# A change to a kernel

A Trainium2 kernel in raw Bass. Each change is traced through the code before it is run; then its result is given, and at the end why.

## The inputs

From the reference program:

~~~python
D_MODEL = 1024
BATCH = 1
SEQ = 512
DEPTH = 1
CHUNK = 64
D_MIX = D_MODEL
HEAD_DIM = 64
D_CONV = D_MIX // 2
D_SPATIAL = D_MIX - D_CONV
N_CONV_GROUPS = D_CONV // HEAD_DIM
N_SP_HEADS = D_SPATIAL // HEAD_DIM
N_MIX_HEADS = N_CONV_GROUPS + N_SP_HEADS
CONV_WIDTH = 3
SP_BLOCK = 128
D_IN = 3 * D_CONV + 2 * D_SPATIAL
N_EXPERTS = 16
N_EXPERT_GROUPS = 4
EXPERTS_PER_GROUP = N_EXPERTS // N_EXPERT_GROUPS
TOP_K = 2
D_EXPERT = D_MODEL // 2
N_ADA = 6
EPS = 1e-6
kernel_name = "hybrid_conv_gmlp_grouped_moe_adaln"
_drawn_inputs = setup_inputs
def setup_inputs(seed: int = 0) -> dict:
    key = jax.random.key(seed)
    ks = jax.random.split(key, 20)
    f32 = jnp.float32
    nrm = lambda k, shape, s: jax.random.normal(k, shape, f32) * s
    return {
        "x": nrm(ks[0], (BATCH, SEQ, D_MODEL), 1.0),
        "c": nrm(ks[1], (BATCH, D_MODEL), 1.0),
        "w_ada": nrm(ks[2], (DEPTH, D_MODEL, N_ADA * D_MODEL), 0.2 * D_MODEL ** -0.5),
        "b_ada": nrm(ks[3], (DEPTH, N_ADA * D_MODEL), 0.02),
        "norm1_g": 1.0 + nrm(ks[4], (DEPTH, D_MODEL), 0.02),
        "norm2_g": 1.0 + nrm(ks[5], (DEPTH, D_MODEL), 0.02),
        "w_in": nrm(ks[6], (DEPTH, D_MODEL, D_IN), D_MODEL ** -0.5),
        "conv_w": nrm(ks[7], (DEPTH, CONV_WIDTH, D_CONV), CONV_WIDTH ** -0.5),
        "conv_b": nrm(ks[8], (DEPTH, D_CONV), 0.02),
        "sp_norm_g": 1.0 + nrm(ks[9], (DEPTH, D_SPATIAL), 0.02),
        "sp_w": nrm(ks[10], (DEPTH, N_SP_HEADS, SP_BLOCK, SP_BLOCK), SP_BLOCK ** -0.5),
        "sp_b": 1.0 + nrm(ks[11], (DEPTH, N_SP_HEADS, SP_BLOCK), 0.02),
        "mix_out_g": 1.0 + nrm(ks[12], (DEPTH, D_MIX), 0.02),
        "w_out": nrm(ks[13], (DEPTH, D_MIX, D_MODEL), D_MIX ** -0.5),
        "router_w": nrm(ks[14], (D_MODEL, N_EXPERTS), D_MODEL ** -0.5),
        "router_b": nrm(ks[15], (N_EXPERTS,), 0.01),
        "exp_w_gate": nrm(ks[16], (DEPTH, N_EXPERTS, D_MODEL, D_EXPERT), D_MODEL ** -0.5),
        "exp_w_up": nrm(ks[17], (DEPTH, N_EXPERTS, D_MODEL, D_EXPERT), D_MODEL ** -0.5),
        "exp_w_down": nrm(ks[18], (DEPTH, N_EXPERTS, D_EXPERT, D_MODEL), D_EXPERT ** -0.5),
        "final_g": 1.0 + nrm(ks[19], (D_MODEL,), 0.02),
    }
def setup_inputs(seed=0):
    import zlib
    import numpy as np
    out = dict(_drawn_inputs(seed))
    spreads = {}
    factors = {'norm1_g': 8.0,
     'norm2_g': 7.048,
     'conv_b': 64.0,
     'sp_norm_g': 8.0,
     'sp_b': 8.0,
     'mix_out_g': 8.0,
     'router_b': 4.941,
     'final_g': 7.967}
    for name, (base, spread) in spreads.items():
        noise = np.random.default_rng([zlib.crc32(name.encode()), seed]).standard_normal(out[name].shape)
        drawn = base * np.exp(spread * noise) if base else spread * noise
        out[name] = __import__('jax').numpy.asarray(drawn.astype(out[name].dtype))
    for name, factor in factors.items():
        out[name] = (out[name] * factor).astype(out[name].dtype)
    return out
~~~

## The kernel

This version passes the check below. Parts that the changes do not touch are left out, as marked.

~~~python
from contextlib import ExitStack
import concourse.bass as bass
from concourse import mybir
ALU = mybir.AluOpType
ACT = mybir.ActivationFunctionType
F32 = mybir.dt.float32
F32R = mybir.dt.float32r
F16 = mybir.dt.float16
I32 = mybir.dt.int32
AX = mybir.AxisListType
P = 128
BANK = 512
EPS = 1e-6
BIG = 1e30
def trunk_kernel(nc, x, c, w_ada, b_ada, norm1_g, norm2_g, w_in, conv_w, conv_b, sp_norm_g, sp_w,
                 sp_b, mix_out_g, w_out, router_w, router_b, exp_w_gate, exp_w_up, exp_w_down,
                 final_g, out):
    _, SEQ, D = x.shape
    E = router_w.shape[1]
    F = exp_w_gate.shape[3]
    T = SEQ // P
    CAP_TILES = SEQ // P
    K = D // P
    KF = F // P
    DC = conv_b.shape[1]
    DS = sp_norm_g.shape[1]
    H = sp_w.shape[1]
    HD = DS // H
    CT = DC // P
    G = 4
    assert SEQ == BANK and F == BANK and DC == BANK and DS == BANK and K == 8 and T == 4 and E == 16
    UNIT = 2048
    RING = 12
    PIECE = UNIT // 2
    SLOTS = 4
    CHUNK_COLS = [4, 3, 1, 2, 0]
    ada_units = {0: 0, 1: 16, 2: 26}
    chunk_units = [8, 10, 12, 14, 24, 34, 36]
    W_OUT_HALF = [1, 0]
    FIRST_MOE_UNIT = 38
    FIRST_MOE_PIECE = 28
    STEP_UNITS, STEP_PIECES = 6, 12
    def on_pool(n):
        return n % 3 == 2
    def pool_count(n):
        return sum(on_pool(m) for m in range(n))
    def dve_count(n):
        return sum(not on_pool(m) for m in range(n))
    POOL_STEP, DVE_STEP = pool_count(12), dve_count(12)
    POOL_0, DVE_0 = FIRST_MOE_PIECE + pool_count(8), dve_count(8)
    BASE = -(-nc.sbuf_base // 32) * 32
    KB = 1024
    RING_AT = BASE
    SPLIT_AT = RING_AT + RING * UNIT * 4
    X_AT = SPLIT_AT + SLOTS * 2 * PIECE * 4
    HT_AT = X_AT + T * D * 4
    A_AT = HT_AT + 32 * KB
    B_AT, C_AT = A_AT + 8 * KB, A_AT + 16 * KB
    S_AT = A_AT + 24 * KB
    CONST_AT = S_AT + 6 * KB
    def at(name, offset, shape, dt):
        return nc.alloc_sbuf_tensor_at(name, shape, dt, offset=offset)
# ... lines 63 to 68 left out
    v_tok = at("v_tok", A_AT, [P, T, DS], F32)
    w_s = at("w_s", B_AT, [P, H, P], F32)
    u_tok = at("u_tok", B_AT, [P, T, DS], F32)
    diag1 = at("diag1", A_AT, [P, T, P], F32)
    square1 = at("square1", A_AT + 4 * KB, [P, D], F32)
    vrows = at("vrows", C_AT, [P, P], F32)
    ada0 = at("ada0", C_AT + 512, [P, BANK], F32)
    colrows = at("colrows", C_AT + 4 * KB, [16, P], F32)
    y_conv = at("y_conv", A_AT, [P, CT, SEQ], F32)
    z = at("z", C_AT, [P, CT, SEQ], F32)
    y_sq = at("y_sq", C_AT, [P, CT, SEQ], F32)
    conv_std = at("conv_std", B_AT + 4 * KB, [P, SEQ], F32)
    conv_r = at("conv_r", B_AT + 6 * KB, [P, SEQ], F32)
    ones_row = at("ones_row", B_AT, [P, P], F32)
    colrows2 = at("colrows2", B_AT + 1 * KB, [16, P], F32)
    g2_b = at("g2_b", C_AT, [P, D], F32)
    g1_b = at("g1_b", C_AT + 4 * KB, [P, D], F32)
    scale2_b = at("scale2_b", A_AT, [P, D], F32)
    shift2_b = at("shift2_b", A_AT + 4 * KB, [P, D], F32)
    h2_tok = at("h2_tok", B_AT, [P, 2, D], F32)
    wsT = at("wsT", S_AT, [P, H, P], F32)
    spg_b = at("spg_b", S_AT + 4 * KB, [P, DS], F32)
    ada1 = at("ada1", S_AT, [P, BANK], F32)
    ada2 = at("ada2", S_AT + 2 * KB, [P, BANK], F32)
    n2_row = at("n2_row", S_AT + 4 * KB, [P, BANK], F32)
    diag2 = at("diag2", S_AT, [P, T, P], F32)
# ... lines 95 to 108 left out
    def keep_late(name, cols, dt, parts=P):
        t = at(name, late[0], [parts, cols], dt)
        late[0] += -(-cols * (2 if dt == F16 else 4) // 32) * 32
        return t
# ... lines 113 to 140 left out
    def keep(name, cols):
        t = at(name, o[0], [P, cols], F32)
        o[0] += -(-cols * 4 // 32) * 32
        return t
    ident = keep("ident", P)
# ... lines 146 to 149 left out
    mod2 = keep("mod2", 16)
    st = keep("st", 96)
    assert o[0] <= nc.sbuf_usable_end, (o[0], nc.sbuf_usable_end)
    C_COL, N1_COL, N2_COL, MIX_COL, CW_COL, CB_COL, SPB_COL, NV = 0, 8, 16, 24, 32, 44, 48, 56
    ss1, r1, ssv, rv = st[:, 0:4], st[:, 4:8], st[:, 8:12], st[:, 12:16]
    ssp, rsp = st[:, 16:48], st[:, 48:80]
    ss2, r2, epsc = st[:, 80:84], st[:, 84:88], st[:, 88:89]
    with ExitStack() as ctx:
        bank = ctx.enter_context(nc.psum_tensor("bank", [P, 8, BANK], F32))
        def sem(name):
            return ctx.enter_context(nc.semaphore(name))
        h2_dram = nc.dram_tensor("h2_dram", [SEQ, D], F32).ap()
        y_dram = nc.dram_tensor("y_dram", [E * P, D], F32).ap()
        landed = [sem(f"unit_landed{s}") for s in range(RING)]
        x_in = [sem(f"x_in{t}") for t in range(T)]
        vec_in, ws_in, spg_in, n2_in, rw_in, rb_in, fin_in = map(sem, (
            "vectors_in", "w_s_in", "sp_gain_in", "norm2_row_in", "router_w_in", "router_b_in", "final_gain_in"))
        ada_b_in = [sem(f"ada_bias_in{q}") for q in range(3)]
        hi_ready, lo_pool, lo_dve, piece_used, ada_used = map(sem, (
            "hi_ready", "lo_by_pool", "lo_by_dve", "piece_used", "ada_unit_used"))
        step, pool_step = sem("dve_step"), sem("pool_step")
        consts, s_eps, s_ho, s_hones, s_expT, s_expand, s_ones, s_late = map(sem, (
            "identity_ready", "eps_ready", "head_ones_set", "head_ones_ready", "expand_turned", "expand_ready",
            "ones_row_ready", "late_constants"))
        s_vT, s_vcols, s_silu_c, s_ws_masked, s_wsT, s_wsT_sb = map(sem, (
            "vectors_turned", "vectors_ready", "silu_c_ready", "w_s_masked", "w_s_turned", "w_s_ready"))
        s_sq1, s_std1, s_diag1, s_xT, s_ada_row, s_colrows, s_cols, s_mod1 = map(sem, (
            "x_squares", "x_rms", "diag1_ready", "x_turned", "ada0_row_ready", "colrows_in", "columns_turned", "mod1_ready"))
        s_modded, s_hT = sem("h_modulated"), sem("h_split")
        s_chunk = sem("chunk_bank_done")
        s_gelu, s_vsq, s_vstd, s_vn, s_c, s_mixed, s_gated = map(sem, (
            "gelu_done", "v_squares", "v_rms", "v_normed", "c_ready", "v_mixed", "sp_gated"))
        s_z, s_spsq, s_spred, s_spstd, s_spn = map(sem, ("ch_ready", "sp_squares", "sp_sums", "sp_rms", "sp_normed"))
        s_y, s_ysq, s_nsum, s_nstd, s_rc, s_exp = map(sem, (
            "conv_y_ready", "conv_squares", "conv_sums", "conv_rms", "conv_r_ready", "conv_r_spread"))
        s_spT, s_sphi, s_yT = map(sem, ("sp_turned", "sp_hi_ready", "y_split"))
        s_adaq, s_bc, s_bcev, s_col2, s_cols2, s_mod2 = map(sem, (
            "ada_rows_ready", "row_spread", "row_kept", "colrows2_in", "columns2_turned", "mod2_ready"))
        s_x1, s_sq2, s_std2, s_diag2, s_x2T, s_h2T, s_lgT, s_lgTs, s_lg, s_exp2 = map(sem, (
            "x1_ready", "x1_squares", "x1_rms", "diag2_ready", "x1_turned", "h2T_ready", "logits_done", "logits_kept",
            "logits_turned", "router_exp"))
        s_h2a, s_h2b = sem("h2_scaled"), sem("h2_shifted")
        s_h2st = [sem("h2_stored0"), sem("h2_stored1")]
        s_mask, s_rank, s_oh, s_idx, s_tok, s_route = map(sem, (
            "mask_ready", "rank_done", "onehot_ready", "tokens_found", "tok_of_ready", "routing_done"))
        gathered = [sem("tokens_gathered0"), sem("tokens_gathered1")]
        s_xrTh, s_xThi, s_xTlo, s_silu, s_act, s_fT, s_fThi, s_fTlo, s_yev = map(sem, (
            "tokens_turned", "xT_hi_ready", "xT_lo_ready", "silu_done", "act_ready", "act_turned", "fT_hi_ready",
            "fT_lo_ready", "outputs_kept"))
# ... lines 199 to 204 left out
        def rt(n):
            return routing[:, n, :]
        def bank_k(b):
            return bank[:, b, :].rearrange("p (k n) -> p k n", n=P)
        row_f, over_f = routing[:, 23, 0:2 * T], routing[:, 24, :]
        def wait_bank(eng, n, b):
            if b < 3:
                eng.wait_ge(s_chunk, 3 * n + b + 1)
            else:
                eng.wait_ge(piece_used, 4 * n + 4)
# ... lines 215 to 217 left out
        def rows_of(w, e):
            return w[0, e].rearrange("(k p) n -> p k n", p=P)
        def ada_third(u):
            return next((q for q in range(3) if ada_units[q] <= u < ada_units[q] + K), None)
        def chunk_unit(p):
            return chunk_units[p // 4] + (p % 4) // 2
        def moe_piece(h, n):
            return FIRST_MOE_PIECE + 8 + STEP_PIECES * h + n
        def moe_unit(p):
            return FIRST_MOE_UNIT + (p - FIRST_MOE_PIECE) // 2
        def raw_of(p):
            u = chunk_unit(p) if p < FIRST_MOE_PIECE else moe_unit(p)
            return ring[:, u % RING, (p % 2) * PIECE:(p % 2 + 1) * PIECE]
        OV_TILES = CAP_TILES - 1
        OV_PE, OV_DVE = 6, 9 + 2 * T
        def overflow(eng, tile, skip, before=None, expert=None):
# ... lines 234 to 252 left out
        def _(sp):
            def freed(u):
                q = ada_third(u)
                if q is not None:
                    sp.wait_ge(ada_used, 8 * q + u - ada_units[q] + 1)
                elif u < FIRST_MOE_UNIT:
                    first = next(n for n in range(7) if chunk_units[n] <= u < chunk_units[n] + 2)
                    sp.wait_ge(lo_pool, 4 * first + 2 * (u - chunk_units[first]) + 2)
                else:
                    n = 2 * (u - FIRST_MOE_UNIT) + 2
                    sp.wait_ge(lo_pool, FIRST_MOE_PIECE + pool_count(n))
                    sp.wait_ge(lo_dve, dve_count(n))
            def load(u, src, k):
                sp.dma_start(slot_view(u, k), src).then_inc(landed[u % RING], 16)
            def slot_view(u, k):
                return ring[:, u % RING, :].rearrange("p (k n) -> p k n", k=k)
            def vec(row, n, src):
                sp.dma_start(vrows[row:row + n, :], src).then_inc(vec_in, 16)
            vec(C_COL, K, c.rearrange("b (k p) -> (b k) p", p=P))
            vec(N1_COL, K, norm1_g.rearrange("b (k p) -> (b k) p", p=P))
# ... lines 273 to 294 left out
            def expert_unit(u, n, e):
                if n < 4:
                    w = exp_w_gate if n < 2 else exp_w_up
                    load(u, rows_of(w, e)[:, 4 * (n % 2):4 * (n % 2) + 4, :], 4)
                else:
                    load(u, rows_of(exp_w_down, e - 1)[:, 2 * (n - 4):2 * (n - 4) + 2, :], 2)
# ... lines 301 to 304 left out
            def keep_y(e, parity, count):
                sp.wait_ge(s_yev, count)
                sp.dma_start(y_rows_dram[e, 0:P, :], y_rows[:, parity, :]).then_inc(y_stored[parity], 16)
            def load_step(i, h, store=True):
                for n in range(STEP_UNITS):
                    sp.wait_ge(piece_used, i * (2 * STEP_PIECES) + (moe_piece(h, 2 * n + 1) + 1))
                    expert_unit(54 + 6 * h + n, n, i * 2 + (3 + h))
                    if n == 3 and store:
                        keep_y(i * 2 + (h - 1), (h + 1) % 2, i * 4 + 2 * h)
# ... lines 314 to 325 left out
            def ov_tokens():
                sp.wait_ge(lo_pool, POOL_0 + 15 * POOL_STEP + pool_count(4))
                sp.wait_ge(lo_dve, DVE_0 + 15 * DVE_STEP + dve_count(4))
                sp.dma_start(ov_h2[:], h2_dram.rearrange("(t p) d -> p t d", p=P)).then_inc(ov_h2_in, 16)
            def ov_weights(e):
                sp.wait_ge(ov_pe, e * (OV_TILES * OV_PE))
                for n, w in enumerate((exp_w_gate, exp_w_up, exp_w_down)):
                    src = w[0, bass.ds(e, 1)].rearrange("a (k p) n -> p (a k) n", p=P)
                    sp.dma_start(ov_w[:, n, :].rearrange("p (k n) -> p k n", n=w.shape[3]), src).then_inc(ov_in, 16)
            overflow(sp, None, (ov_in, 48), ov_tokens, ov_weights)
            sp.wait_ge(ov_over, 1)
# ... lines 337 to 344 left out
        def _(pool):
            nc.gpsimd.memset(ident[:], 0.0).then_inc(pool_step, 1)
            pool.wait_ge(pool_step, 1)
            nc.gpsimd.affine_select(out=ident[:], in_=ident[:], compare_op=ALU.not_equal, fill=1.0,
                                    base=0, pattern=[[-1, P]], channel_multiplier=1).then_inc(consts, 1)
            def low(p, ready):
                pool.wait_ge(hi_ready, ready)
                nc.gpsimd.tensor_tensor(w_lo[:, p % SLOTS, :], raw_of(p), w_hi[:, p % SLOTS, :].bitcast(F32),
                                        ALU.subtract).then_inc(lo_pool, 1)
            def gather(e, parity, count, before=None):
                nc.gpsimd.tensor_copy(tok_now[:, parity:parity + 1], tok_of[:, bass.ds(e, 1)]).then_inc(pool_step, 1)
                pool.wait_ge(pool_step, count + 2)
                if before:
                    before()
                pool.indirect_dma_start(x_rows[:, parity, :], None, h2_dram,
                                        bass.IndirectOffsetOnAxis(ap=tok_now[:, parity:parity + 1], axis=0))\
                    .then_inc(gathered[parity], 16)
# ... lines 362 to 364 left out
            nc.gpsimd.iota(slot_iota[:], pattern=[[1, P]], base=0, channel_multiplier=0,
                           allow_small_or_imprecise_dtypes=True).then_inc(s_late, 1)
            nc.gpsimd.iota(tok_id[:], pattern=[[P, T]], base=0, channel_multiplier=1,
                           allow_small_or_imprecise_dtypes=True).then_inc(s_late, 1)
            nc.gpsimd.memset(ones16[:], 1.0).then_inc(s_late, 1)
            pool.wait_ge(s_late, 3)
# ... lines 371 to 386 left out
            gather(2, 0, 2)
            def pool_step_of(i, h, fetch=True):
                def low_of(n):
                    low(moe_piece(h, n), i * 24 + (moe_piece(h, n) + 1))
                if fetch:
                    pool.wait_ge(s_xrTh, i * 4 + (2 * h + 4))
                    gather(i * 2 + (3 + h), (1 + h) % 2, i * 2 + (3 + h), lambda: low_of(2))
                else:
                    low_of(2)
                for n in range(3, STEP_PIECES):
                    if on_pool(n):
                        low_of(n)
# ... lines 399 to 416 left out
        def _(act_e):
            def bias_rows(dst, q):
                for j in range(4):
                    col = q * UNIT + j * BANK
                    act_e.dma_start(dst[32 * j:32 * j + 1, :], b_ada[0:1, col:col + BANK]).then_inc(ada_b_in[q], 16)
            bias_rows(ada0, 0)
            for t in range(T):
                act_e.dma_start(xs[:, t, :], x[0, t * P:(t + 1) * P, :]).then_inc(x_in[t], 16)
                if t == 1:
                    act_e.dma_start(w_s[:], sp_w[0].rearrange("h i j -> i h j")).then_inc(ws_in, 16)
            act_e.dma_start(spg_b[:], sp_norm_g.broadcast_to([P, DS])).then_inc(spg_in, 16)
            act_e.wait_ge(s_vcols, 1)
            nc.scalar.activation(vcols[:, 0:K], vcols[:, 0:K], ACT.Silu).then_inc(s_silu_c, 1)
            act_e.wait_ge(s_eps, 1)
            for t in range(T):
                act_e.wait_ge(x_in[t], 16)
                nc.scalar.activation(square1[:], xs[:, t, :], ACT.Square, accum_out=ss1[:, t:t + 1]).then_inc(s_sq1, 1)
                act_e.wait_ge(s_sq1, t + 1)
            nc.scalar.activation(ss1, ss1, ACT.Sqrt, bias=epsc, scale=1.0 / D).then_inc(s_std1, 1)
            act_e.wait_ge(s_ada_row, 4)
            for j in range(4):
                act_e.dma_start(colrows[4 * j:4 * j + 4, :], ada0[32 * j:32 * j + 1, :]).then_inc(s_colrows, 16)
            def high(p, u, i=0):
                if p % 2 == 0:
                    act_e.wait_ge(landed[u % RING], i * 16 + 16 * (u // RING + 1))
                if not (isinstance(i, int) and p < SLOTS):
                    act_e.wait_ge(piece_used, i * 24 + (p - SLOTS + 1))
                nc.scalar.activation(w_hi[:, p % SLOTS, :], raw_of(p), ACT.Copy).then_inc(hi_ready, 1)
            def high1(p):
                high(p, chunk_unit(p) if p < FIRST_MOE_PIECE else moe_unit(p))
            act_e.wait_ge(s_mod1, 2)
            for k in range(K):
                act_e.wait_ge(s_xT, k + 1)
                nc.scalar.activation(bank[:, k, :], bank[:, k, :], ACT.Identity, bias=mod1[:, k:k + 1],
                                     scale=mod1[:, 8 + k:9 + k]).then_inc(s_modded, 1)
# ... lines 452 to 463 left out
            act_e.wait_ge(s_vsq, 4)
            nc.scalar.activation(ssv, ssv, ACT.Sqrt, bias=epsc, scale=1.0 / DS).then_inc(s_vstd, 1)
            for p in range(12, 16):
                high1(p)
# ... lines 468 to 478 left out
            act_e.wait_ge(s_spred, T)
            nc.scalar.activation(ssp, ssp, ACT.Sqrt, bias=epsc, scale=1.0 / HD).then_inc(s_spstd, 1)
            for p in range(16, 20):
                high1(p)
# ... lines 483 to 487 left out
                nc.scalar.activation(hT_hi[:, 4 + m, :], bank[:, m, :], ACT.Copy,
                                     scale=vcols[:, MIX_COL + 4 + m:MIX_COL + 5 + m]).then_inc(s_sphi, 1)
            for p in range(20, 24):
                high1(p)
            act_e.wait_ge(s_nsum, 1)
            nc.scalar.activation(conv_std[:], bank[:, 6, :], ACT.Sqrt, bias=epsc, scale=1.0 / HD).then_inc(s_nstd, 1)
            act_e.wait_ge(s_adaq, 10)
            for j in range(2):
                act_e.dma_start(colrows2[4 * j:4 * j + 4, :], ada1[64 + 32 * j:65 + 32 * j, :]).then_inc(s_col2, 16)
                act_e.dma_start(colrows2[8 + 4 * j:12 + 4 * j, :], ada2[32 * j:32 * j + 1, :]).then_inc(s_col2, 16)
            for n, dst in enumerate((g1_b, scale2_b, g2_b, shift2_b)):
                for half in range(2):
                    act_e.wait_ge(s_bc, 2 * n + half + 1)
                    nc.scalar.activation(dst[:, half * BANK:(half + 1) * BANK], bank[:, (2 * n + half) % 4, :],
                                         ACT.Copy).then_inc(s_bcev, 1)
                if n == 1:
                    high1(24)
# ... lines 505 to 509 left out
            for t in range(T):
                act_e.wait_ge(s_x1, T + t + 1)
                nc.scalar.activation(bank[:, 6:8, :].rearrange("p a b -> p (a b)"), xs[:, t, :], ACT.Square,
                                     accum_out=ss2[:, t:t + 1]).then_inc(s_sq2, 1)
                act_e.wait_ge(s_sq2, t + 1)
                nc.scalar.activation(ss2[:, t:t + 1], ss2[:, t:t + 1], ACT.Sqrt, bias=epsc,
# ... lines 516 to 526 left out
            def turned_high(count):
                for half in range(2):
                    act_e.wait_ge(s_xrTh, count + half)
                    nc.scalar.activation(xT_hi[:, 4 * half:4 * half + 4, :], bank_k(4 + half), ACT.Copy).then_inc(s_xThi, 1)
            def act_high(count):
                act_e.wait_ge(s_fT, count)
                nc.scalar.activation(fT_hi[:], bank_k(4), ACT.Copy).then_inc(s_fThi, 1)
            def silu(parity, count):
                act_e.wait_ge(piece_used, count)
                nc.scalar.activation(act[:, parity, :], bank[:, 2 * parity, :], ACT.Silu).then_inc(s_silu, 1)
# ... lines 537 to 541 left out
            for n in range(4):
                high1(moe_piece(0, n))
            def act_step_of(i, h, turn=True):
                def high_of(n):
                    p = moe_piece(h, n)
                    high(p, moe_unit(p), i)
# ... lines 548 to 562 left out
            def ov_act_tile(e, j, tile):
                act_e.wait_ge(ov_pe, tile * OV_PE + 2)
                nc.scalar.activation(ov_act[:], bank[:, 2, :], ACT.Silu).then_inc(ov_silu, 1)
            overflow(act_e, ov_act_tile, (ov_silu, OV_TILES))
            for t in range(T):
                act_e.wait_ge(s_t2, t + 1)
                nc.scalar.activation(out_sb[:, t, :], xs[:, t, :], ACT.Square, accum_out=ss1[:, t:t + 1]).then_inc(s_sq3, 1)
                act_e.wait_ge(s_sq3, t + 1)
                nc.scalar.activation(ss1[:, t:t + 1], ss1[:, t:t + 1], ACT.Sqrt, bias=epsc, scale=1.0 / D).then_inc(s_t3, 1)
        @block.vector
        def _(dve):
            v = nc.vector
            chain = [0]
            def link(ins):
                chain[0] += 1
                ins.then_inc(step, 1)
                dve.wait_ge(step, chain[0])
            v.memset(epsc, EPS).then_inc(s_eps, 1)
            link(v.memset(head_ones4[:], 0.0))
            for j in range(4):
                v.memset(head_ones4[0:64, 32 * j:32 * j + 1], 1.0).then_inc(s_ho, 1)
                v.memset(head_ones4[64:P, 32 * j + 1:32 * j + 2], 1.0).then_inc(s_ho, 1)
            dve.wait_ge(s_ho, 8)
            v.tensor_copy(head_ones[:], head_ones4[:, 0:32]).then_inc(s_hones, 1)
            dve.wait_ge(s_vT, 1)
# ... lines 588 to 592 left out
            for a in range(2):
                dve.wait_ge(s_wsT, a + 1)
                v.tensor_copy(wsT[:, 4 * a:4 * a + 4, :], bank_k(4 + a)).then_inc(s_wsT_sb, 1)
            dve.wait_ge(s_std1, 1)
            link(v.reciprocal(r1, ss1))
            dve.wait_ge(consts, 1)
            for t in range(T):
                v.tensor_scalar(diag1[:, t, :], ident[:], r1[:, t:t + 1], None, ALU.mult).then_inc(s_diag1, 1)
            dve.wait_ge(ada_b_in[0], 64)
            dve.wait_ge(ada_used, 8)
            for j in range(4):
                r = slice(32 * j, 32 * j + 1)
                v.tensor_tensor(ada0[r, :], ada0[r, :], bank[r, 7, :], ALU.add).then_inc(s_ada_row, 1)
            dve.wait_ge(s_cols, 1)
            v.tensor_copy(mod1[:, 0:8], bank[:, 6, 256:264]).then_inc(s_mod1, 1)
            v.scalar_tensor_tensor(out=mod1[:, 8:16], in0=bank[:, 6, 264:272], scalar=1.0,
                                   in1=vcols[:, N1_COL:N1_COL + 8], op0=ALU.add, op1=ALU.mult).then_inc(s_mod1, 1)
            for k in range(K):
                dve.wait_ge(s_modded, k + 1)
                link(v.tensor_copy(hT_hi[:, k, :], bank[:, k, :]))
# ... lines 613 to 642 left out
            for j in range(4):
                r = slice(32 * j, 32 * j + 1)
                v.tensor_tensor(ada1[r, :], ada1[r, :], bank[r, 7, :], ALU.add).then_inc(s_adaq, 1)
            for t in range(CT):
                dve.wait_ge(s_c, t + 1)
# ... lines 648 to 670 left out
            for j in range(4):
                r = slice(32 * j, 32 * j + 1)
                v.tensor_tensor(ada2[r, :], ada2[r, :], bank[r, 5, :], ALU.add).then_inc(s_adaq, 1)
            dve.wait_ge(s_adaq, 8)
            for j in range(2):
                r = slice(32 * j, 32 * j + 1)
                v.scalar_tensor_tensor(out=ada2[r, :], in0=ada2[r, :], scalar=1.0, in1=n2_row[r, :],
                                       op0=ALU.add, op1=ALU.mult).then_inc(s_adaq, 1)
            for t in range(CT):
                dve.wait_ge(s_exp, t + 1)
                link(v.scalar_tensor_tensor(out=y_conv[:, t, :], in0=y_conv[:, t, :],
                                            scalar=vcols[:, MIX_COL + t:MIX_COL + t + 1], in1=bank[:, t, :],
                                            op0=ALU.mult, op1=ALU.mult))
                link(v.tensor_copy(hT_hi[:, t, :], y_conv[:, t, :]))
                v.tensor_tensor(hT_lo[:, t, :], y_conv[:, t, :], hT_hi[:, t, :].bitcast(F32), ALU.subtract).then_inc(s_yT, 1)
            dve.wait_ge(s_cols2, 1)
            v.tensor_copy(mod2[:], bank[:, 0, 0:16]).then_inc(s_mod2, 1)
            for half in range(2):
                if half == 0:
                    dve.wait_ge(s_bcev, 2)
                cols = slice(half * BANK, (half + 1) * BANK)
                for t in range(T):
                    b = t + 4 * (1 - half)
                    wait_bank(dve, 5 + half, t)
                    link(v.tensor_tensor(bank[:, b, :], bank[:, b, :], g1_b[:, cols], ALU.mult))
                    v.tensor_tensor(xs[:, t, cols], xs[:, t, cols], bank[:, b, :], ALU.add).then_inc(s_x1, 1)
            dve.wait_ge(s_col2, 64)
            dve.wait_ge(s_bcev, 8)
            for t in range(T):
                dve.wait_ge(s_std2, t + 1)
                link(v.reciprocal(r2[:, t:t + 1], ss2[:, t:t + 1]))
                v.tensor_scalar(diag2[:, t, :], ident[:], r2[:, t:t + 1], None, ALU.mult).then_inc(s_diag2, 1)
            for t in range(T):
                if t >= 2:
# ... lines 705 to 709 left out
            def r4(n, m=E):
                return routing[:, n, 0:T * m].rearrange("p (t e) -> p t e", t=T)
# ... lines 712 to 723 left out
            def half_of(n):
                return routing[:, n, 0:2 * T * G].rearrange("p (g a) -> p g a", a=2)
            link(v.tensor_tensor(half_of(9), pair[:, :, :, 0], pair[:, :, :, 1], ALU.max))
            link(v.tensor_tensor(half_of(10), pair[:, :, :, 0], pair[:, :, :, 1], ALU.min))
            def g1(n):
                return routing[:, n, 0:T * G]
# ... lines 730 to 734 left out
            def first_highest(values, idx, width, tmp, one):
                m = routing[:, tmp, 0:T]
                mb = m.rearrange("p (t o) -> p t o", o=1).broadcast_to([P, T, width])
                cand = r4(tmp + 1, width)
                link(v.tensor_reduce(m, values, AX.X, ALU.max))
                link(v.tensor_tensor(cand, values, mb, ALU.is_equal))
                link(v.scalar_tensor_tensor(out=cand, in0=cand, scalar=-2.0 * E, in1=idx, op0=ALU.mult, op1=ALU.add))
                link(v.tensor_reduce(m, cand, AX.X, ALU.min))
                link(v.tensor_tensor(one, cand, mb, ALU.is_equal))
# ... lines 744 to 765 left out
            def onehots(e):
                if e >= 2:
                    dve.wait_ge(s_idx, e - 1)
                for t in range(T):
                    v.tensor_scalar(onehot[:, e % 2, t, :], slot_iota[:], rankm[:, t * E + e:t * E + e + 1], None,
                                    ALU.is_equal).then_inc(s_oh, 1)
            def tokens(e):
                dve.wait_ge(s_idx, e + 1)
                v.tensor_copy(tok_of[:, e:e + 1], bank[:, 3 + 4 * (e % 2), 0:1]).then_inc(s_tok, 1)
            def low(p, ready):
                dve.wait_ge(hi_ready, ready)
                v.tensor_tensor(w_lo[:, p % SLOTS, :], raw_of(p), w_hi[:, p % SLOTS, :].bitcast(F32),
                                ALU.subtract).then_inc(lo_dve, 1)
            def low_static(ns):
                for n in ns:
                    if not on_pool(n):
                        low(FIRST_MOE_PIECE + n, FIRST_MOE_PIECE + n + 1)
# ... lines 783 to 813 left out
            def turned_low(count):
                for half in range(2):
                    dve.wait_ge(s_xThi, count + half)
                    v.tensor_tensor(xT_lo[:, 4 * half:4 * half + 4, :], bank_k(4 + half),
                                    xT_hi[:, 4 * half:4 * half + 4, :].bitcast(F32), ALU.subtract).then_inc(s_xTlo, 1)
            def act_low(count):
                dve.wait_ge(s_fThi, count)
                v.tensor_tensor(fT_lo[:], bank_k(4), fT_hi[:].bitcast(F32), ALU.subtract).then_inc(s_fTlo, 1)
            def gated_act(parity, count, used):
                dve.wait_ge(s_silu, count)
                dve.wait_ge(piece_used, used)
                v.tensor_tensor(act[:, parity, :], act[:, parity, :], bank[:, 2 * parity + 1, :], ALU.mult).then_inc(s_act, 1)
            def keep_outputs(parity, used, stored=None):
                if stored is not None:
                    dve.wait_ge(y_stored[parity], stored)
                dve.wait_ge(piece_used, used)
                for half in range(2):
                    cols = slice(half * BANK, (half + 1) * BANK)
                    v.tensor_tensor(y_rows[:, parity, cols], bank[:, 6 + half, :], g2_b[:, cols], ALU.mult).then_inc(s_yev, 1)
# ... lines 833 to 836 left out
            for n in range(4):
                if not on_pool(n):
                    low(moe_piece(0, n), moe_piece(0, n) + 1)
            def dve_step_of(i, h, turn=True, keep=True, stored=True):
                def low_of(n):
                    m = n % STEP_PIECES
                    if not on_pool(m):
                        low(moe_piece(h, n), i * 24 + (moe_piece(h, n) + 1))
# ... lines 845 to 868 left out
            def ov_expert(e):
                dve.wait_ge(ov_h2_in, 16)
                dve.wait_ge(ov_dve, e * (OV_TILES * OV_DVE) + e * 2)
                v.tensor_copy(ov_rank[:], rankm[:].rearrange("p (t e) -> p t e", e=E)[:, :, bass.ds(e, 1)]
                              .rearrange("p t o -> p (t o)")).then_inc(ov_dve, 1)
                v.tensor_copy(ov_comb[:], comb[:].rearrange("p (t e) -> p t e", e=E)[:, :, bass.ds(e, 1)]
                              .rearrange("p t o -> p (t o)")).then_inc(ov_dve, 1)
# ... lines 876 to 904 left out
            def finish(t):
                dve.wait_ge(s_t3, t + 1)
                nc.vector.reciprocal(r1[:, t:t + 1], ss1[:, t:t + 1]).then_inc(s_r3, 1)
                dve.wait_ge(s_r3, t + 1)
                if t == 0:
                    dve.wait_ge(fin_in, 16)
                nc.vector.scalar_tensor_tensor(out=out_sb[:, t, :], in0=xs[:, t, :], scalar=r1[:, t:t + 1], in1=fin_b[:],
                                               op0=ALU.mult, op1=ALU.mult).then_inc(s_t4, 1)
# ... lines 913 to 923 left out
        def _(pe):
            mm = nc.tensor.matmul
            pe.wait_ge(consts, 1)
            pe.wait_ge(vec_in, 16 * 7)
            nc.tensor.transpose(bank[:, 6, 0:NV], vrows[0:NV, :], ident[0:NV, 0:NV]).then_inc(s_vT, 1)
            pe.wait_ge(s_hones, 1)
            nc.tensor.transpose(bank[:, 3, 0:P], head_ones4[:], ident[:]).then_inc(s_expT, 1)
            def ada(q, b, between=None):
                for k in range(K):
                    u = ada_units[q] + k
                    pe.wait_ge(landed[u % RING], 16 * (u // RING + 1))
                    for j in range(4):
                        m = mm(bank[32 * j:32 * j + 1, b, :], vcols[:, k:k + 1], ring[:, u % RING, j * BANK:(j + 1) * BANK],
                               start=(k == 0), stop=(k == K - 1))
                    m.then_inc(ada_used, 1)
                    if between:
                        between(k)
            def turn_x(k, diag):
                for t in range(T):
                    m = mm(bank[:, k, t * P:(t + 1) * P], xs[:, t, k * P:(k + 1) * P], diag[:, t, :], start=True, stop=True)
                return m
            def in_ada0(k):
                if k == 4:
                    pe.wait_ge(s_ws_masked, 1)
                    for h in range(H):
                        m = nc.tensor.transpose(bank[:, 4 + h // 4, (h % 4) * P:(h % 4 + 1) * P], w_s[:, h, :], ident[:])
                        if h % 4 == 3:
                            m.then_inc(s_wsT, 1)
                if k == 6:
                    pe.wait_ge(s_diag1, T)
                    pe.wait_ge(s_expand, 1)
                    for kk in range(2):
                        turn_x(kk, diag1).then_inc(s_xT, 1)
            pe.wait_ge(s_silu_c, 1)
            ada(0, 7, in_ada0)
            for k in range(2, 4):
                turn_x(k, diag1).then_inc(s_xT, 1)
            pe.wait_ge(s_wsT_sb, 2)
            for k in range(4, 6):
                turn_x(k, diag1).then_inc(s_xT, 1)
            pe.wait_ge(s_colrows, 64)
            nc.tensor.transpose(bank[:, 6, 256:272], colrows[:], ident[0:16, 0:16]).then_inc(s_cols, 1)
            pe.wait_ge(s_mod1, 2)
            turn_x(6, diag1).then_inc(s_xT, 1)
            pe.wait_ge(s_ada_row, 4)
            turn_x(7, diag1).then_inc(s_xT, 1)
            def three(out_ap, lhs, rhs, first, last):
                (a_hi, a_lo), (b_hi, b_lo) = lhs, rhs
                mm(out_ap, a_hi, b_hi, start=first, stop=False)
                mm(out_ap, a_lo, b_hi, start=False, stop=False)
                return mm(out_ap, a_hi, b_lo, start=False, stop=last)
            def weights(p, cols):
                v = [w[:, p % SLOTS, :].rearrange("p (k n) -> p k n", n=BANK) for w in (w_hi, w_lo)]
                return lambda kk: (v[0][:, kk, cols], v[1][:, kk, cols])
            def chunk(n, first_bank, by_token, k_order=range(8), between=None):
                for q in range(4):
                    p = 4 * n + q
                    if n == 0:
                        pe.wait_ge(s_hT, max(2 * q + 2, 4))
                    pe.wait_ge(lo_pool, p + 1)
                    for b in range(4):
                        tile = slice(b * P, (b + 1) * P)
                        for kk in range(2):
                            k = k_order[2 * q + kk]
                            first, last = (q == 0 and kk == 0), (q == 3 and kk == 1)
                            if by_token:
                                m = three(bank[:, first_bank + b, :], (hT_hi[:, k, tile], hT_lo[:, k, tile]),
                                          weights(p, slice(0, BANK))(kk), first, last)
                            else:
                                m = three(bank[:, first_bank + b, :], weights(p, tile)(kk),
                                          (hT_hi[:, k, :], hT_lo[:, k, :]), first, last)
                        if q == 3 and b < 3:
                            m.then_inc(s_chunk, 1)
                    m.then_inc(piece_used, 1)
                    if between:
                        between(q)
# ... lines 1000 to 1015 left out
            ada(1, 7)
            pe.wait_ge(s_adaq, 4)
            chunk(4, 4, False)
            pe.wait_ge(s_spn, T)
# ... lines 1020 to 1032 left out
            for t in range(CT):
                mm(bank[:, t, :], expand[32 * t:32 * t + 32, :], conv_r[32 * t:32 * t + 32, :], start=True, stop=True).then_inc(s_exp, 1)
            rows = ((ada1, 0), (ada2, 0), (ada2, 64), (ada1, 64))
            def spread(n):
                src, r = rows[n]
                for half in range(2):
                    q = slice(r + 32 * half, r + 32 * half + 1)
                    mm(bank[:, (2 * n + half) % 4, :], ones_row[q, :], src[q, :], start=True, stop=True).then_inc(s_bc, 1)
            def in_o0(q):
                if q == 1:
                    pe.wait_ge(s_yT, 8)
                    pe.wait_ge(s_ones, 1)
                    pe.wait_ge(s_adaq, 10)
                    spread(0)
                    spread(1)
                if q == 2:
                    pe.wait_ge(s_bcev, 4)
                    spread(2)
                    spread(3)
                if q == 3:
                    pe.wait_ge(s_col2, 64)
                    pe.wait_ge(s_bcev, 8)
                    nc.tensor.transpose(bank[:, 0, 0:16], colrows2[:], ident[0:16, 0:16]).then_inc(s_cols2, 1)
            pe.wait_ge(s_adaq, 8)
            pe.wait_ge(s_nstd, 1)
            chunk(5, 4, True, [4, 5, 6, 7, 0, 1, 2, 3], in_o0)
            pe.wait_ge(s_mod2, 1)
            chunk(6, 0, True, [4, 5, 6, 7, 0, 1, 2, 3])
            pe.wait_ge(s_x1, 2 * T)
            pe.wait_ge(s_sq2, T)
            pe.wait_ge(s_diag2, T)
            for k in range(K):
                turn_x(k, diag2).then_inc(s_x2T, 1)
            pe.wait_ge(rw_in, 16)
            for k in range(K):
# ... lines 1068 to 1090 left out
            def turn_rows(parity, count):
                pe.wait_ge(gathered[parity], count)
                for k in range(K):
                    m = nc.tensor.transpose(bank[:, 4 + k // 4, (k % 4) * P:(k % 4 + 1) * P],
                                            x_rows[:, parity, k * P:(k + 1) * P], ident[:])
                    if k == 3:
                        m.then_inc(s_xrTh, 1)
                m.then_inc(s_xrTh, 1)
# ... lines 1099 to 1115 left out
            def turn_act(parity, count):
                pe.wait_ge(s_act, count)
                for k in range(KF):
                    m = nc.tensor.transpose(bank[:, 4, k * P:(k + 1) * P], act[:, parity, k * P:(k + 1) * P], ident[:])
                m.then_inc(s_fT, 1)
            def out_proj(ps, waits):
                for k, p in enumerate(ps):
                    waits(k)
                    w = weights(p, slice(0, BANK))
                    for half in range(2):
                        m = three(bank[:, 6 + half, :], (fT_hi[:, k, :], fT_lo[:, k, :]), w(half), k == 0, k == KF - 1)
                    m.then_inc(piece_used, 1)
# ... lines 1128 to 1131 left out
            turn_rows(1, 16)
            def pe_step_of(i, h, turn=True):
                par = (1 + h) % 2
                pe.wait_ge(s_xTlo, i * 4 + (2 * h + 4))
# ... lines 1136 to 1145 left out
                def waits(k):
                    n = 8 + k
                    if on_pool(n):
                        pe.wait_ge(lo_pool, i * (2 * POOL_STEP) + (POOL_0 + POOL_STEP * h + pool_count(n + 1)))
                    else:
                        pe.wait_ge(lo_dve, i * (2 * DVE_STEP) + (DVE_0 + DVE_STEP * h + dve_count(n + 1)))
# ... lines 1152 to 1161 left out
            def last_waits(k):
                if on_pool(k):
                    pe.wait_ge(lo_pool, POOL_0 + POOL_STEP * 15 + pool_count(k + 1))
                else:
                    pe.wait_ge(lo_dve, DVE_0 + DVE_STEP * 15 + dve_count(k + 1))
# ... lines 1167 to 1204 left out
_INS = ['x', 'c', 'w_ada', 'b_ada', 'norm1_g', 'norm2_g', 'w_in', 'conv_w', 'conv_b', 'sp_norm_g', 'sp_w', 'sp_b',
        'mix_out_g', 'w_out', 'router_w', 'router_b', 'exp_w_gate', 'exp_w_up', 'exp_w_down', 'final_g']
def kernel(**inputs):
# ... lines 1208 to 1212 left out
    for name in _INS:
        a = _np.ascontiguousarray(inputs[name])
        arrays[f"in_{name}"] = a
        args.append(nc.dram_tensor(f"in_{name}", a.shape, mybir.dt.from_np(a.dtype), kind="ExternalInput").ap())
    out = nc.dram_tensor("out", inputs["x"].shape, F32, kind="ExternalOutput").ap()
# ... lines 1218 to 1221 left out
~~~

## The check

Each version is built for the chip and then run in the instruction-level simulator with its race detector on. The run must end, and the outputs must be finite and agree with the reference within bounds. A version can fail by a data race, a semaphore race, a deadlock, NaN or inf, wrong values, a read of memory that it has not written, or a refusal by the build. The simulator fills memory that was never written with NaN and refuses most reads of bytes that still belong to an earlier tile.

## Change 1, to the kernel above

~~~diff
--- before.py
+++ after.py
@@ -73,14 +73,12 @@
     square1 = at("square1", A_AT + 4 * KB, [P, D], F32)
     vrows = at("vrows", C_AT, [P, P], F32)
     ada0 = at("ada0", C_AT + 512, [P, BANK], F32)
-    colrows = at("colrows", C_AT + 4 * KB, [16, P], F32)
     y_conv = at("y_conv", A_AT, [P, CT, SEQ], F32)
     z = at("z", C_AT, [P, CT, SEQ], F32)
     y_sq = at("y_sq", C_AT, [P, CT, SEQ], F32)
     conv_std = at("conv_std", B_AT + 4 * KB, [P, SEQ], F32)
     conv_r = at("conv_r", B_AT + 6 * KB, [P, SEQ], F32)
     ones_row = at("ones_row", B_AT, [P, P], F32)
-    colrows2 = at("colrows2", B_AT + 1 * KB, [16, P], F32)
     g2_b = at("g2_b", C_AT, [P, D], F32)
     g1_b = at("g1_b", C_AT + 4 * KB, [P, D], F32)
     scale2_b = at("scale2_b", A_AT, [P, D], F32)
@@ -153,7 +151,7 @@
     C_COL, N1_COL, N2_COL, MIX_COL, CW_COL, CB_COL, SPB_COL, NV = 0, 8, 16, 24, 32, 44, 48, 56
     ss1, r1, ssv, rv = st[:, 0:4], st[:, 4:8], st[:, 8:12], st[:, 12:16]
     ssp, rsp = st[:, 16:48], st[:, 48:80]
-    ss2, r2, epsc = st[:, 80:84], st[:, 84:88], st[:, 88:89]
+    ss2, r2, epsc, one_col = st[:, 80:84], st[:, 84:88], st[:, 88:89], st[:, 89:90]
     with ExitStack() as ctx:
         bank = ctx.enter_context(nc.psum_tensor("bank", [P, 8, BANK], F32))
         def sem(name):
@@ -173,8 +171,8 @@
             "ones_row_ready", "late_constants"))
         s_vT, s_vcols, s_silu_c, s_ws_masked, s_wsT, s_wsT_sb = map(sem, (
             "vectors_turned", "vectors_ready", "silu_c_ready", "w_s_masked", "w_s_turned", "w_s_ready"))
-        s_sq1, s_std1, s_diag1, s_xT, s_ada_row, s_colrows, s_cols, s_mod1 = map(sem, (
-            "x_squares", "x_rms", "diag1_ready", "x_turned", "ada0_row_ready", "colrows_in", "columns_turned", "mod1_ready"))
+        s_sq1, s_std1, s_diag1, s_xT, s_ada_row, s_cols, s_mod1 = map(sem, (
+            "x_squares", "x_rms", "diag1_ready", "x_turned", "ada0_row_ready", "columns_turned", "mod1_ready"))
         s_modded, s_hT = sem("h_modulated"), sem("h_split")
         s_chunk = sem("chunk_bank_done")
         s_gelu, s_vsq, s_vstd, s_vn, s_c, s_mixed, s_gated = map(sem, (
@@ -183,8 +181,8 @@
         s_y, s_ysq, s_nsum, s_nstd, s_rc, s_exp = map(sem, (
             "conv_y_ready", "conv_squares", "conv_sums", "conv_rms", "conv_r_ready", "conv_r_spread"))
         s_spT, s_sphi, s_yT = map(sem, ("sp_turned", "sp_hi_ready", "y_split"))
-        s_adaq, s_bc, s_bcev, s_col2, s_cols2, s_mod2 = map(sem, (
-            "ada_rows_ready", "row_spread", "row_kept", "colrows2_in", "columns2_turned", "mod2_ready"))
+        s_adaq, s_bc, s_bcev, s_cols2, s_mod2 = map(sem, (
+            "ada_rows_ready", "row_spread", "row_kept", "columns2_turned", "mod2_ready"))
         s_x1, s_sq2, s_std2, s_diag2, s_x2T, s_h2T, s_lgT, s_lgTs, s_lg, s_exp2 = map(sem, (
             "x1_ready", "x1_squares", "x1_rms", "diag2_ready", "x1_turned", "h2T_ready", "logits_done", "logits_kept",
             "logits_turned", "router_exp"))
@@ -427,15 +425,12 @@
             act_e.dma_start(spg_b[:], sp_norm_g.broadcast_to([P, DS])).then_inc(spg_in, 16)
             act_e.wait_ge(s_vcols, 1)
             nc.scalar.activation(vcols[:, 0:K], vcols[:, 0:K], ACT.Silu).then_inc(s_silu_c, 1)
-            act_e.wait_ge(s_eps, 1)
+            act_e.wait_ge(s_eps, 2)
             for t in range(T):
                 act_e.wait_ge(x_in[t], 16)
                 nc.scalar.activation(square1[:], xs[:, t, :], ACT.Square, accum_out=ss1[:, t:t + 1]).then_inc(s_sq1, 1)
                 act_e.wait_ge(s_sq1, t + 1)
             nc.scalar.activation(ss1, ss1, ACT.Sqrt, bias=epsc, scale=1.0 / D).then_inc(s_std1, 1)
-            act_e.wait_ge(s_ada_row, 4)
-            for j in range(4):
-                act_e.dma_start(colrows[4 * j:4 * j + 4, :], ada0[32 * j:32 * j + 1, :]).then_inc(s_colrows, 16)
             def high(p, u, i=0):
                 if p % 2 == 0:
                     act_e.wait_ge(landed[u % RING], i * 16 + 16 * (u // RING + 1))
@@ -491,10 +486,6 @@
                 high1(p)
             act_e.wait_ge(s_nsum, 1)
             nc.scalar.activation(conv_std[:], bank[:, 6, :], ACT.Sqrt, bias=epsc, scale=1.0 / HD).then_inc(s_nstd, 1)
-            act_e.wait_ge(s_adaq, 10)
-            for j in range(2):
-                act_e.dma_start(colrows2[4 * j:4 * j + 4, :], ada1[64 + 32 * j:65 + 32 * j, :]).then_inc(s_col2, 16)
-                act_e.dma_start(colrows2[8 + 4 * j:12 + 4 * j, :], ada2[32 * j:32 * j + 1, :]).then_inc(s_col2, 16)
             for n, dst in enumerate((g1_b, scale2_b, g2_b, shift2_b)):
                 for half in range(2):
                     act_e.wait_ge(s_bc, 2 * n + half + 1)
@@ -578,6 +569,7 @@
                 ins.then_inc(step, 1)
                 dve.wait_ge(step, chain[0])
             v.memset(epsc, EPS).then_inc(s_eps, 1)
+            v.memset(one_col, 1.0).then_inc(s_eps, 1)
             link(v.memset(head_ones4[:], 0.0))
             for j in range(4):
                 v.memset(head_ones4[0:64, 32 * j:32 * j + 1], 1.0).then_inc(s_ho, 1)
@@ -603,7 +595,7 @@
             for j in range(4):
                 r = slice(32 * j, 32 * j + 1)
                 v.tensor_tensor(ada0[r, :], ada0[r, :], bank[r, 7, :], ALU.add).then_inc(s_ada_row, 1)
-            dve.wait_ge(s_cols, 1)
+            dve.wait_ge(s_cols, 2)
             v.tensor_copy(mod1[:, 0:8], bank[:, 6, 256:264]).then_inc(s_mod1, 1)
             v.scalar_tensor_tensor(out=mod1[:, 8:16], in0=bank[:, 6, 264:272], scalar=1.0,
                                    in1=vcols[:, N1_COL:N1_COL + 8], op0=ALU.add, op1=ALU.mult).then_inc(s_mod1, 1)
@@ -683,7 +675,7 @@
                                             op0=ALU.mult, op1=ALU.mult))
                 link(v.tensor_copy(hT_hi[:, t, :], y_conv[:, t, :]))
                 v.tensor_tensor(hT_lo[:, t, :], y_conv[:, t, :], hT_hi[:, t, :].bitcast(F32), ALU.subtract).then_inc(s_yT, 1)
-            dve.wait_ge(s_cols2, 1)
+            dve.wait_ge(s_cols2, 2)
             v.tensor_copy(mod2[:], bank[:, 0, 0:16]).then_inc(s_mod2, 1)
             for half in range(2):
                 if half == 0:
@@ -694,7 +686,7 @@
                     wait_bank(dve, 5 + half, t)
                     link(v.tensor_tensor(bank[:, b, :], bank[:, b, :], g1_b[:, cols], ALU.mult))
                     v.tensor_tensor(xs[:, t, cols], xs[:, t, cols], bank[:, b, :], ALU.add).then_inc(s_x1, 1)
-            dve.wait_ge(s_col2, 64)
+            dve.wait_ge(s_cols2, 2)
             dve.wait_ge(s_bcev, 8)
             for t in range(T):
                 dve.wait_ge(s_std2, t + 1)
@@ -938,6 +930,13 @@
                     m.then_inc(ada_used, 1)
                     if between:
                         between(k)
+            def row_to_columns(src, r, b, col):
+                for half in range(2):
+                    q = slice(r + 32 * half, r + 32 * half + 1)
+                    for c4 in range(4):
+                        m = mm(bank[:, b, col + 4 * half + c4:col + 4 * half + c4 + 1], src[q, c4 * P:(c4 + 1) * P],
+                               one_col[q, :], start=True, stop=True)
+                return m
             def turn_x(k, diag):
                 for t in range(T):
                     m = mm(bank[:, k, t * P:(t + 1) * P], xs[:, t, k * P:(k + 1) * P], diag[:, t, :], start=True, stop=True)
@@ -961,12 +960,12 @@
             pe.wait_ge(s_wsT_sb, 2)
             for k in range(4, 6):
                 turn_x(k, diag1).then_inc(s_xT, 1)
-            pe.wait_ge(s_colrows, 64)
-            nc.tensor.transpose(bank[:, 6, 256:272], colrows[:], ident[0:16, 0:16]).then_inc(s_cols, 1)
+            pe.wait_ge(s_ada_row, 4)
+            row_to_columns(ada0, 0, 6, 256).then_inc(s_cols, 1)
+            row_to_columns(ada0, 64, 6, 264).then_inc(s_cols, 1)
+            turn_x(7, diag1).then_inc(s_xT, 1)
             pe.wait_ge(s_mod1, 2)
             turn_x(6, diag1).then_inc(s_xT, 1)
-            pe.wait_ge(s_ada_row, 4)
-            turn_x(7, diag1).then_inc(s_xT, 1)
             def three(out_ap, lhs, rhs, first, last):
                 (a_hi, a_lo), (b_hi, b_lo) = lhs, rhs
                 mm(out_ap, a_hi, b_hi, start=first, stop=False)
@@ -1050,9 +1049,9 @@
                     spread(2)
                     spread(3)
                 if q == 3:
-                    pe.wait_ge(s_col2, 64)
                     pe.wait_ge(s_bcev, 8)
-                    nc.tensor.transpose(bank[:, 0, 0:16], colrows2[:], ident[0:16, 0:16]).then_inc(s_cols2, 1)
+                    row_to_columns(ada1, 64, 0, 0).then_inc(s_cols2, 1)
+                    row_to_columns(ada2, 0, 0, 8).then_inc(s_cols2, 1)
             pe.wait_ge(s_adaq, 8)
             pe.wait_ge(s_nstd, 1)
             chunk(5, 4, True, [4, 5, 6, 7, 0, 1, 2, 3], in_o0)
~~~

### Trace

1. Hunks in order.
- The SBUF names `colrows` (C_AT + 4 KB) and `colrows2` (B_AT + 1 KB) go.
- `one_col = st[:, 89:90]` is added inside the 96-column `st`.
- Semaphores `s_colrows` and `s_col2` go.
- ACT waits `s_eps` at 2 instead of 1. Its four colrows DMAs and their `s_ada_row` wait go. Its four colrows2 DMAs and their `s_adaq` 10 wait go.
- DVE gains `v.memset(one_col, 1.0)`, and waits `s_cols` 2, `s_cols2` 2, and `s_cols2` 2 again before diag2.
- PE gains `row_to_columns`, with one-row matmuls into bank 6 columns 256 to 271 and bank 0 columns 0 to 15. The order around banks 6 and 7 becomes: `s_ada_row` wait, columns, `turn_x(7)`, `s_mod1` wait, `turn_x(6)`. In `in_o0` the transpose is replaced by two calls.

2. `one_col`: is column 89 free, and is it written before PE reads it? `ss2` is 80:84, `r2` is 84:88, `epsc` is 88:89, and `ssp` and `rsp` end at 80. The printed code gives 89 to nothing else. The memset increments `s_eps` to 2. ACT waits 2, then makes `s_std1`; DVE waits `s_std1`, later makes `s_ada_row`; PE waits `s_ada_row` 4. That chain carries the memset's completion to PE. The two `s_eps` increments come from the same engine in order, and the only printed wait asks for both, so it cannot be met by one alone.

3. Are the matmul operands legal? `src[q, c4*P:(c4+1)*P]` is [1, 128] at partition 0, 32, 64 or 96; `one_col[q, :]` is [1, 1] at that same partition; the output is [128, 1] in one bank. The contraction is one row, so the output is src times 1.0, laid on 128 partitions. `spread` already takes one-row fp32 operands at rows 64 and 96, from `rows = ((ada1, 0), (ada2, 0), (ada2, 64), (ada1, 64))`. Every matmul is its own complete group with `start=True`. The bank-wide clearing of written bits that the Trainium skill's PSUM page describes removes bits, not data, so earlier columns keep their values.

4. Do the columns land as before? The old `colrows[4*j:4*j+4]` took ada0 row 32j, so column 256 + 4j + c held chunk c. New: r = 0 gives 256 to 259 from row 0 and 260 to 263 from row 32; r = 64 gives 264 to 267 from row 64 and 268 to 271 from row 96. These agree. For mod2, the old layout put ada1 rows 64 and 96 in 0 to 7 and ada2 rows 0 and 32 in 8 to 15. The new calls give the same.

5. Second site, `in_o0` at q = 3. Is bank 0 free and are the rows ready? `pe.wait_ge(s_adaq, 10)` stands at q = 1, and `pe.wait_ge(s_bcev, 8)` precedes the new matmuls, so ACT has finished reading banks 0 to 3. Chunk 5 accumulates in banks 4 to 7, so clearing bits in bank 0 does not touch its groups. DVE reads after `s_cols2` 2, which is the last column's increment.

6. What did the removed `s_adaq` 10 and `s_col2` waits also protect? ACT's write of `scale2_b` at A_AT over `y_conv` follows `s_bc`, and PE issued `spread` only after `s_yT` 8 and `s_adaq` 10. The diag2 writes at S_AT over ada1 come after `s_cols2` 2 and `s_bcev` 8, so both the column matmuls and the spreads have read those rows. No protection was lost here.

7. First site, WAR on banks. Bank 7: `turn_x(7)` overwrites the ada sums that DVE reads in `ada0[r, :] + bank[r, 7, :]`. `pe.wait_ge(s_ada_row, 4)` now stands earlier in the PE stream and still precedes it. Bank 6: DVE reads 256:272 for mod1 after `s_cols` 2, and `turn_x(6)` follows `s_mod1` 2. No cycle arises, since nothing PE does before `s_mod1` depends on it.

8. Who counts on the order of the `s_xT` increments? Each `turn_x` adds one. Before the change the order was 0, 1, 2, 3, 4, 5, 6, 7, so a count of k + 1 meant bank k was written. Now the order is 0, 1 (inside ada), 2, 3, 4, 5, 7, 6. The consumer is unchanged:
`act_e.wait_ge(s_xT, k + 1)` then `activation(bank[:, k, :], bank[:, k, :], ACT.Identity, ...)`.
k = 0: wait 1, bank 0, from `turn_x(0)`. k = 3: wait 4, bank 3. k = 5: wait 6, bank 5. k = 6: wait 7, but the seventh increment is that of `turn_x(7)`, and the access is to bank 6. k = 7: wait 8, made by `turn_x(6)`, and bank 7 was written earlier, which is fine.

9. Is k = 6 ordered some other way? ACT's loop begins after `act_e.wait_ge(s_mod1, 2)`. PE issues `turn_x(6)` after that very same wait. So both are released by the same DVE event and run alongside each other. ACT goes through banks 0 to 5 and then reads and writes bank 6 with only `s_xT` ≥ 7 behind it. PE waits for nothing from ACT's loop before `turn_x(6)`. The Trainium skill's tensor-engine page says matmuls complete in program order, so the seventh increment indeed precedes the writes of `turn_x(6)`. ACT's six earlier activations may well let PE finish first in time, but time is not an ordering: no semaphore edge leads from `turn_x(6)` to ACT's access of bank 6. The same access is also a TensorE write and a ScalarE read and write on one bank.

10. Does DVE add anything? It waits `s_modded` k + 1 and reads bank k; for k = 6 it inherits ACT's missing edge, so its copy is also unordered with `turn_x(6)`. The left-out lines after it likely restore no edge before ACT's access; the ACT loop lines are printed whole up to the increment.

11. Weighing. The column layout, the operands, `one_col` and the removed waits close. The swap of `turn_x(7)` ahead of `turn_x(6)` without changing the consumer's count leaves bank 6 unordered between PE and ACT on every schedule. The forecast is that the race detector reports PE's write of bank 6 against ACT's access; wrong values would follow only if ACT caught up in time.

Verdict before the run: it fails with a data race (chance of passing: 4 in 100).

### Result

The version failed with a data race.

~~~text
PsumBankConflict: PSUM bank conflict (core 0): PE WRITE(bank) and the earlier PE WRITE(bank) both use PSUM bank 6, partitions 0-31, and nothing orders them: the earlier instruction is PE instruction #70 and engine PE is only synchronized with PE instructions through #50. PSUM collision: two Tensor Engine matmuls from different row tiles (stationary operands at SBUF partitions 0 and 32, tiling mode 32x128) write the same PSUM bank quadrant (partitions 0-127 and 0-127) without ordering. The PE array runs different row tiles of one tiling mode concurrently; on trn2 this is NRT error 1004 (PSUM_COLLISION) at 4 or more fp32 columns per matmul and silently wrong sums at 1-2 columns.
Prior Instruction I-2323 :  PE Matmult out=[dt.float32@bank_set+3331:[[4096, 128], [1, 1]]] in=[dt.float32@st_124_set+89:[[96, 1], [1, 1]], dt.float32@ada0_61_set+384:[[512, 1], [1, 128]]] start_tensor_calc=True stop_tensor_calc=True tile_size=(32, 128) tile_position=(0, 0) 
Current Instruction I-2324 :  PE Matmult out=[dt.float32@bank_set+3332:[[4096, 128], [1, 1]]] in=[dt.float32@st_124_set+3161:[[96, 1], [1, 1]], dt.float32@ada0_61_set+16384:[[512, 1], [1, 128]]] start_tensor_calc=True stop_tensor_calc=True tile_size=(32, 128) tile_position=(32, 0) 
~~~

## Trying a fix

The trace did not find the reported fault; step 3 checked only operands and written bits. In `row_to_columns(ada0, 0, 6, 256)` the four `half` 0 matmuls have their operands at partition 0, the next four at partition 32. I-2323 ends the first four (`ada0` offset 384, row tile (0, 0)); I-2324 opens the others (row tile (32, 0)). Both write bank 6 on all partitions, and queue order alone does not order these row tiles. The added helper brought this. The call at row 64 repeats it, as do both `in_o0` calls in bank 0. A repair can make PE wait for each row's last matmul before the next row; a wait inside the helper covers every pair, and the DVE counts then become 4. Step 9's fault, hidden behind it, is cured if ACT waits for all eight `s_xT` increments before bank 6.

~~~diff
--- before.py
+++ after.py
@@ -442,5 +442,5 @@
             act_e.wait_ge(s_mod1, 2)
             for k in range(K):
-                act_e.wait_ge(s_xT, k + 1)
+                act_e.wait_ge(s_xT, K if k == 6 else k + 1)
                 nc.scalar.activation(bank[:, k, :], bank[:, k, :], ACT.Identity, bias=mod1[:, k:k + 1],
                                      scale=mod1[:, 8 + k:9 + k]).then_inc(s_modded, 1)
@@ -596,5 +596,5 @@
                 r = slice(32 * j, 32 * j + 1)
                 v.tensor_tensor(ada0[r, :], ada0[r, :], bank[r, 7, :], ALU.add).then_inc(s_ada_row, 1)
-            dve.wait_ge(s_cols, 2)
+            dve.wait_ge(s_cols, 4)
             v.tensor_copy(mod1[:, 0:8], bank[:, 6, 256:264]).then_inc(s_mod1, 1)
             v.scalar_tensor_tensor(out=mod1[:, 8:16], in0=bank[:, 6, 264:272], scalar=1.0,
@@ -676,5 +676,5 @@
                 link(v.tensor_copy(hT_hi[:, t, :], y_conv[:, t, :]))
                 v.tensor_tensor(hT_lo[:, t, :], y_conv[:, t, :], hT_hi[:, t, :].bitcast(F32), ALU.subtract).then_inc(s_yT, 1)
-            dve.wait_ge(s_cols2, 2)
+            dve.wait_ge(s_cols2, 4)
             v.tensor_copy(mod2[:], bank[:, 0, 0:16]).then_inc(s_mod2, 1)
             for half in range(2):
@@ -687,5 +687,5 @@
                     link(v.tensor_tensor(bank[:, b, :], bank[:, b, :], g1_b[:, cols], ALU.mult))
                     v.tensor_tensor(xs[:, t, cols], xs[:, t, cols], bank[:, b, :], ALU.add).then_inc(s_x1, 1)
-            dve.wait_ge(s_cols2, 2)
+            dve.wait_ge(s_cols2, 4)
             dve.wait_ge(s_bcev, 8)
             for t in range(T):
@@ -931,5 +931,5 @@
                     if between:
                         between(k)
-            def row_to_columns(src, r, b, col):
+            def row_to_columns(src, r, b, col, done, count):
                 for half in range(2):
                     q = slice(r + 32 * half, r + 32 * half + 1)
@@ -937,5 +937,6 @@
                         m = mm(bank[:, b, col + 4 * half + c4:col + 4 * half + c4 + 1], src[q, c4 * P:(c4 + 1) * P],
                                one_col[q, :], start=True, stop=True)
-                return m
+                    m.then_inc(done, 1)
+                    pe.wait_ge(done, count + half + 1)
             def turn_x(k, diag):
                 for t in range(T):
@@ -962,6 +963,6 @@
                 turn_x(k, diag1).then_inc(s_xT, 1)
             pe.wait_ge(s_ada_row, 4)
-            row_to_columns(ada0, 0, 6, 256).then_inc(s_cols, 1)
-            row_to_columns(ada0, 64, 6, 264).then_inc(s_cols, 1)
+            row_to_columns(ada0, 0, 6, 256, s_cols, 0)
+            row_to_columns(ada0, 64, 6, 264, s_cols, 2)
             turn_x(7, diag1).then_inc(s_xT, 1)
             pe.wait_ge(s_mod1, 2)
@@ -1051,6 +1052,6 @@
                 if q == 3:
                     pe.wait_ge(s_bcev, 8)
-                    row_to_columns(ada1, 64, 0, 0).then_inc(s_cols2, 1)
-                    row_to_columns(ada2, 0, 0, 8).then_inc(s_cols2, 1)
+                    row_to_columns(ada1, 64, 0, 0, s_cols2, 0)
+                    row_to_columns(ada2, 0, 0, 8, s_cols2, 2)
             pe.wait_ge(s_adaq, 8)
             pe.wait_ge(s_nstd, 1)
~~~

Each row tile's four matmuls now finish before PE issues the next tile's, in bank 6 and in bank 0. PE waits only for its own earlier increments, so no deadlock follows. Both semaphores end at 4, which DVE asks for before it reads the columns or overwrites the rows. ACT reaches bank 6 after the eighth `s_xT` increment, made by `turn_x(6)`. The remaining risk is a left-out consumer of `s_xT` or a buffer ordering that a removed DMA supplied. Chance of passing: 85 in 100.

The patched version passed the check.

The run confirms that the row tiles are ordered in banks 6 and 0 and that the new counts hold; the patched version was not run on a chip. The patch cures the fault and keeps the change. The helper's wait after each site's fourth row is more order than the collision needs. The `s_xT` hunk was not run alone, so its need rests on step 9's reading.

## Why change 1 failed

The deciding rule is in the message and in the Trainium skill's PSUM page: different row tiles must not write one bank at the same time, and software must order them. A chip would be harmed too: that page measured silently wrong sums at 1-2 columns, and these outputs are one column wide. Before the change one transpose of `colrows`, or of `colrows2`, made all sixteen columns, so no second row tile took part.

The trace in hindsight. Right outcome, but by a wrong cause. Step 9's missing edge (ACT's bank 6 access after `s_xT` 7, unordered with `turn_x(6)`) is real by the code; the run stopped earlier, so no run reported that race. The patched version removes it: ACT waits for `K` increments at `k == 6`, and the eighth is that of `turn_x(6)`.

Step 3 saw partitions "0, 32, 64 or 96" and closed the operands on bits and groups, without asking whether those row tiles may share a bank. Step 5 cleared bank 0 in the same way. Step 11's "the operands" among what "close" is false. Its forecast pair, "PE's write of bank 6 against ACT's access", is false: the reported pair is two PE writes.

To carry over. When one transpose or matmul is split into small matmuls whose operands start at different 32-partition rows, check whether two of them, in one tiling mode, write the same 32-partition quadrant of one PSUM bank with no semaphore wait or explicit drain between them; PE queue order does not order different row tiles of one tiling mode.
